# Attention, convolutional FFN, gated linear recurrence and second FFN on 512 tokens

A Trainium2 kernel in Tile, and a series of changes to it. Each change is traced through the code, then its result is given.

The kernel keeps activations transposed, features on partitions and 512 tokens along the free dimension, and computes most matrix products as three products of high and low parts, those of the streamed weights mostly made by `split`. Weights stream through `rawp`, `whp` and `wlp`, four slots each, with `next_unit` keeping two units ahead; products accumulate in four `mm` and four `pa` PSUM banks. In the attention phase a table of fractional positions built by `place` interleaves projection groups, softmax steps, transposes and value products of eight tiles, and `pe` keeps their TensorE instructions in program order. After that come `out_proj`, an FFN, the recurrent block, part of whose ScalarE work is chained by `after`, a second `out_proj` and a second FFN. Tile derives the remaining ordering from tile accesses and from slots.

## The inputs

The reference program's inputs, by name, type and shape:

~~~text
x: float32 [1, 512, 1024]
attn_norm: float32 [1, 1024]
attn_w_in: float32 [1, 1024, 3072]
attn_w_out: float32 [1, 1024, 1024]
a_q_norm: float32 [1, 64]
a_k_norm: float32 [1, 64]
b_q_norm: float32 [1, 64]
b_k_norm: float32 [1, 64]
b_sub_norm: float32 [1, 128]
b_lam_q1: float32 [1, 64]
b_lam_k1: float32 [1, 64]
b_lam_q2: float32 [1, 64]
b_lam_k2: float32 [1, 64]
rec_norm: float32 [1, 1024]
rec_w_in: float32 [1, 1024, 2048]
rec_conv_w: float32 [1, 4, 1024]
rec_conv_b: float32 [1, 1024]
rec_gate_a_w: float32 [1, 8, 128, 128]
rec_gate_a_b: float32 [1, 1024]
rec_gate_x_w: float32 [1, 8, 128, 128]
rec_gate_x_b: float32 [1, 1024]
rec_a_param: float32 [1, 1024]
rec_w_out: float32 [1, 1024, 1024]
ffn_norm: float32 [2, 1024]
ffn_w_up: float32 [2, 1024, 6144]
ffn_conv_w: float32 [2, 3, 6144]
ffn_conv_b: float32 [2, 6144]
ffn_w_down: float32 [2, 3072, 1024]
~~~

## The kernel

This version passes the check below.

~~~python
import math
from contextlib import ExitStack
from functools import partial
import numpy as np
import concourse.bass as bass
import concourse.tile as tile
from concourse import mybir
from concourse.masks import make_identity
from concourse._compat import with_exitstack
F32 = mybir.dt.float32
F32R = mybir.dt.float32r
AF = mybir.ActivationFunctionType
ALU = mybir.AluOpType
AX = mybir.AxisListType
PSUM = bass.MemoryType.PSUM
P = 128
S = 512
D = 1024
KC = D // P
NB = S // P
FF = 3072
NJ = FF // P
HD = 64
NT = 8
ORDER = (4, 5, 6, 7, 0, 1, 2, 3)
BATCHES = ((0, 1), (2,), (3,))
PLACES = dict(qk=9, sc=(12, 14, 16), tr=(18.5, 20.7, 23.5, 25.2), step=1, out=27.3, norm=29)
LAST = dict(qk=7.5, sc=(9.8, 10.5, 11.2), tr=(12.7, 13.4, 14.2, 15), step=0.35, out=16.2, norm=18)
OUT_GROUP = 0.65
TOK = 17
EARLY = 4
V_BUFS = 3
WARM = 8
EPS = 1e-6
LAM_INIT = 0.8 - 0.6 * math.exp(-0.3 * 0)
SLOPES = [float(np.float32(2.0 ** (-8.0 * (h + 1) / 12))) for h in range(12)]
C_ATTN_G = 0
C_FFN_G = (8, 16)
C_REC_G = 24
C_AQ, C_AK, C_BQ, C_BK, C_BS = 32, 33, 34, 35, 36
C_RCW = 37
C_RCB = 69
C_GAB = 77
C_GXB = 85
C_AP = 93
C_FCW = (101, 293)
C_FCB = (245, 437)
NPAR = 485
@with_exitstack
def trunk(
    ctx: ExitStack,
    tc: tile.TileContext,
    xT: bass.AP,
    par: bass.AP,
    lamv: bass.AP,
    dist: bass.AP,
    w_att: bass.AP,
    w_ao: bass.AP,
    w_up: bass.AP,
    w_dn: bass.AP,
    w_ri: bass.AP,
    w_rg: bass.AP,
    w_ro: bass.AP,
    outT: bass.AP,
):
    nc = tc.nc
    V, A, T, G = nc.vector, nc.scalar, nc.tensor, nc.gpsimd
    const = ctx.enter_context(tc.tile_pool(name="const", bufs=1))
    rawp = ctx.enter_context(tc.tile_pool(name="rawp", bufs=4))
    whp = ctx.enter_context(tc.tile_pool(name="whp", bufs=4))
    wlp = ctx.enter_context(tc.tile_pool(name="wlp", bufs=4))
    xp = ctx.enter_context(tc.tile_pool(name="xp", bufs=1))
    actp = ctx.enter_context(tc.tile_pool(name="actp", bufs=1))
    mm = ctx.enter_context(tc.tile_pool(name="mm", bufs=4, space=PSUM))
    pa = ctx.enter_context(tc.tile_pool(name="pa", bufs=4, space=PSUM))
    uid = [0]
    def nm(s):
        uid[0] += 1
        return f"{s}{uid[0]}"
    def bank(s):
        return pa.tile([P, S], F32, tag="pa", name=nm(s))
    def split(src, n=1024):
        hi = whp.tile([P, n], F32R, tag="wh", name=nm("wh"))
        A.copy(hi, src)
        lo = wlp.tile([P, n], F32R, tag="wl", name=nm("wl"))
        V.tensor_tensor(lo, src, hi.bitcast(F32), ALU.subtract)
        return hi, lo
    def load(ap, n=1024, parts=1):
        raw = rawp.tile([P, n], F32, tag="raw", name=nm("raw"))
        for i in range(parts):
            c = slice(i * n // parts, (i + 1) * n // parts)
            nc.sync.dma_start(raw[:, c], ap[:, c])
        return raw
    def wunit(ap, n=1024):
        return split(load(ap, n), n)
    def mm3(out, wh, wl, xh, xl, first, last, order=lambda ins: ins):
        order(T.matmul(out, wh, xh, start=first, stop=False))
        order(T.matmul(out, wh, xl, start=False, stop=False))
        return order(T.matmul(out, wl, xh, start=False, stop=last))
    def mean_rows(name, hi, x, lo):
        A.copy(hi, x)
        V.tensor_tensor(lo, x, hi.bitcast(F32), ALU.subtract)
        ps = bank(name)
        return ps, lambda order: (order(T.matmul(ps, ones_r, hi, start=True, stop=False)),
                                  order(T.matmul(ps, ones_r, lo, start=False, stop=True)))
    todo = []
    ready = []
    AHEAD = 2
    def prefetch(n):
        while todo and len(ready) < n:
            ready.append(wunit(*todo.pop(0)))
    def next_unit():
        prefetch(AHEAD + 1)
        return ready.pop(0)
    last_mm = [None]
    def job(xs, order=range(KC)):
        wh, wl = next_unit()
        ps = mm.tile([P, S], F32, tag="mm", name=nm("mm"))
        for i, k in enumerate(order):
            c = slice(k * P, (k + 1) * P)
            last_mm[0] = mm3(ps, wh[:, c], wl[:, c], xs[k][0], xs[k][1], i == 0, i == KC - 1)
        return ps
    A.preload_act_table_set("natural_log_exp_and_others")
    pt = const.tile([P, NPAR], F32, name="pt")
    A.dma_start(pt[:, :KC], par[:, :KC])
    ident = const.tile([P, P], F32, name="ident")
    make_identity(nc, ident)
    oneb = const.tile([P, 1], F32, name="oneb")
    V.memset(oneb, 1.0 / P)
    ones_r = const.tile([P, P], F32R, name="ones_r")
    V.tensor_copy(ones_r, oneb.to_broadcast([P, P]))
    ones = const.tile([P, P], F32, name="ones")
    V.memset(ones, 1.0 / P)
    epsb = const.tile([P, 1], F32, name="epsb")
    V.memset(epsb, EPS)
    tinyb = const.tile([P, 1], F32, name="tinyb")
    V.memset(tinyb, 1e-30)
    def col(c, n=1):
        return pt[:, c : c + n]
    def rsqrt_small(pool, v, n):
        y = pool.tile([P, n], F32, tag="rsy", name=nm("rsy"))
        A.activation(y, v, AF.Ln)
        A.activation(y, y, AF.Exp, scale=-0.5)
        t = pool.tile([P, n], F32, tag="rst", name=nm("rst"))
        V.tensor_tensor(t, y, y, ALU.mult)
        V.tensor_tensor(t, t, v, ALU.mult)
        V.tensor_scalar(t, t, -0.5, 1.5, ALU.mult, ALU.add)
        V.tensor_tensor(y, y, t, ALU.mult)
        return y
    def softplus_setup():
        sp = const.tile([P, KC], F32, name="sp")
        e = const.tile([P, KC], F32, name="sp_e")
        z = const.tile([P, KC], F32, name="sp_z")
        z2 = const.tile([P, KC], F32, name="sp_z2")
        pa = col(C_AP, KC)
        V.tensor_scalar(z, pa, -1.0, None, ALU.mult)
        V.tensor_tensor(e, pa, z, ALU.max)
        A.activation(e, e, AF.Exp, scale=-1.0)
        V.tensor_scalar(sp, z, 0.0, None, ALU.max)
        V.tensor_scalar(z2, e, 2.0, None, ALU.add)
        V.reciprocal(z2, z2)
        V.tensor_tensor(z, e, z2, ALU.mult)
        V.tensor_tensor(z2, z, z, ALU.mult)
        V.tensor_scalar(e, z2, 2.0 / 17, 2.0 / 15, ALU.mult, ALU.add)
        for n in (13, 11, 9, 7, 5, 3, 1):
            V.tensor_tensor(e, e, z2, ALU.mult)
            V.tensor_scalar(e, e, 2.0 / n, None, ALU.add)
        V.tensor_tensor(e, e, z, ALU.mult)
        V.tensor_tensor(sp, sp, e, ALU.add)
        sp8 = const.tile([P, KC], F32, name="sp8")
        V.tensor_scalar(sp8, sp, 8.0, None, ALU.mult)
        spm8 = const.tile([P, KC], F32, name="spm8")
        V.tensor_scalar(spm8, sp, -8.0, None, ALU.mult)
        return sp8, spm8
    lru = []
    with ExitStack() as actx:
        ap1 = actx.enter_context(tc.tile_pool(name="ap1", bufs=1))
        ap2 = actx.enter_context(tc.tile_pool(name="ap2", bufs=2))
        smp = actx.enter_context(tc.tile_pool(name="smp", bufs=2))
        tiny = actx.enter_context(tc.tile_pool(name="tiny", bufs=4))
        xs = []
        x_acc = [None]
        def x_split(raw, cs):
            for c in cs:
                src = raw[:, (c % 2) * S : (c % 2 + 1) * S]
                hi = xp.tile([P, S], F32R, tag=f"xh{c}", name=nm("xh"))
                last = A.activation(hi, src, AF.Copy, scale=col(C_ATTN_G + c))
                lo = xp.tile([P, S], F32R, tag=f"xl{c}", name=nm("xl"))
                V.scalar_tensor_tensor(lo, src, col(C_ATTN_G + c), hi.bitcast(F32), ALU.mult, ALU.subtract)
                xs.append((hi, lo))
            return last
        def x_square(raw, cs):
            for c in cs:
                sq = smp.tile([P, S], F32, tag="sq", name=nm("xsq"))
                A.activation(sq, raw[:, (c % 2) * S : (c % 2 + 1) * S], AF.Square)
                if c == 0:
                    x_acc[0] = sq
                else:
                    acc = smp.tile([P, S], F32, tag="sm3", name=nm("xacc"))
                    V.tensor_tensor(acc, x_acc[0], sq, ALU.add)
                    x_acc[0] = acc
        dist_a = ap1.tile([P, S], F32, tag="da", name="dist_a")
        dist_b = ap1.tile([P, S], F32, tag="db", name="dist_b")
        lnc = ap1.tile([P, S], F32, tag="lnc", name="lnc")
        rstd = const.tile([P, NB], F32, name="rstd")
        eterm = const.tile([P, NB], F32, name="eterm")
        gq = const.tile([P, 4], F32, name="gq")
        lam = const.tile([P, 1], F32, name="lam")
        def small_setup():
            nc.sync.dma_start(dist_a, dist[0])
            nc.sync.dma_start(lnc, dist[1])
            nc.sync.dma_start(dist_b, dist[2])
            lv = smp.tile([P, 4 * HD], F32, tag="sq", name="lv")
            nc.sync.dma_start(lv, lamv)
            lp = smp.tile([P, 2, HD], F32, tag="sq", name="lp")
            V.tensor_tensor(lp[:, 0], lv[:, 0:HD], lv[:, HD : 2 * HD], ALU.mult)
            V.tensor_tensor(lp[:, 1], lv[:, 2 * HD : 3 * HD], lv[:, 3 * HD :], ALU.mult)
            ls = ap1.tile([P, 2], F32, tag="ls", name="ls")
            V.tensor_reduce(ls, lp, axis=AX.X, op=ALU.add)
            A.activation(ls, ls, AF.Exp)
            V.tensor_tensor(lam, ls[:, 1:2], ls[:, 0:1], ALU.subtract)
            V.tensor_scalar(lam, lam, LAM_INIT, None, ALU.subtract)
        def q_gains():
            V.tensor_scalar(gq[:, 0:1], col(C_AQ), HD ** -0.5, None, ALU.mult)
            V.tensor_copy(gq[:, 1:2], col(C_AK))
            V.tensor_scalar(gq[:, 2:3], col(C_BQ), HD ** -0.5, None, ALU.mult)
            V.tensor_copy(gq[:, 3:4], col(C_BK))
        def token_stats(acc):
            ps = bank("tok")
            for b in range(NB):
                pe(T.matmul(ps[:, b : b + 1], acc[:, b * P : (b + 1) * P], ones[:, :1], start=True, stop=True))
            ssq = tiny.tile([P, NB], F32, tag="ssq", name="ssq")
            V.tensor_scalar(ssq, ps[:, :NB], P / D, EPS, ALU.mult, ALU.add)
            y = rsqrt_small(tiny, ssq, NB)
            V.tensor_copy(rstd, y)
            V.tensor_scalar(eterm, ssq, EPS, None, ALU.mult)
        CW = 3 * P
        setup_mark = [None]
        tiles = [{} for _ in ORDER]
        def pe(ins):
            return tc.keep_in_program_order(ins)
        def first_tile():
            xr = [ap2.tile([P, 13 * P], F32, tag=("pth", "ptl")[u % 2], name=nm("xr"))[:, : 2 * S] for u in range(4)]
            wr = [rawp.tile([P, 2 * CW], F32, tag="raw", name=nm("raw")) for u in range(4)]
            for u in range(4):
                for j in range(2 if u == 0 else 1):
                    cx, cw = (slice(j * S, (j + 1) * S), slice(j * CW, (j + 1) * CW)) if u == 0 else (slice(None),) * 2
                    nc.sync.dma_start(xr[u][:, cx], xT[u][:, cx])
                    nc.sync.dma_start(wr[u][:, cw], w_att[ORDER[0], u][:, cw])
            nc.sync.dma_start(pt[:, KC:], par[:, KC:])
            units = []
            for u in range(4):
                if u:
                    x_split(xr[u], (2 * u, 2 * u + 1))
                    units.append(split(wr[u], 2 * CW))
                    with tc.issue_after(last.ins):
                        x_square(xr[u - 1], (2 * u - 2, 2 * u - 1))
                    continue
                wh = whp.tile([P, 2 * CW], F32R, tag="wh", name=nm("wh"))
                wl = wlp.tile([P, 2 * CW], F32R, tag="wl", name=nm("wl"))
                for j in range(2):
                    cw = slice(j * CW, (j + 1) * CW)
                    last = x_split(xr[0], (j,))
                    with tc.issue_after(last.ins):
                        last = A.copy(wh[:, cw], wr[0][:, cw])
                    V.tensor_tensor(wl[:, cw], wr[0][:, cw], wh[:, cw].bitcast(F32), ALU.subtract)
                units.append((wh, wl))
            x_square(xr[3], (6, 7))
            return units
        def group(n, u, b):
            t = tiles[n]
            if b == 0:
                if u == 0:
                    t["banks"] = [mm.tile([P, S], F32, tag="mm", name=nm("pj")) for _ in range(NB)]
                if n == 0:
                    if u == 0:
                        t["units"] = first_tile()
                    t["w"] = t["units"][u]
                    prefetch(min(u, 2))
                else:
                    t["w"] = next_unit()
            wh, wl = t["w"]
            tb = slice(b * P, (b + 1) * P)
            o = t["banks"][b][:, :CW]
            for j in range(2):
                k = 2 * u + j
                cw = slice(j * CW, (j + 1) * CW)
                pe(T.matmul(o, xs[k][0][:, tb], wh[:, cw], start=k == 0, stop=False))
                pe(T.matmul(o, xs[k][1][:, tb], wh[:, cw], start=False, stop=False))
                pe(T.matmul(o, xs[k][0][:, tb], wl[:, cw], start=False, stop=k == KC - 1))
            if u == 3:
                with tc.high_priority():
                    evacuate(n, b)
                    if n:
                        scale_v(n, b, t["banks"][b][:, 2 * P : CW])
        def evacuate(n, b):
            t = tiles[n]
            if b == 0:
                t["raw"] = ap2.tile([P, NB, 2, P], F32, tag="raw", name=nm("qkraw"))
                t["v"] = ap2.tile([P, NB, 2 * P], F32R, tag="v", name=nm("v"), bufs=V_BUFS)
                if n == 0:
                    t["vraw"] = smp.tile([P, S], F32, tag="t", name=nm("vraw"), bufs=1)
            pj = t["banks"][b]
            A.copy(t["raw"][:, b].rearrange("p i e -> p (i e)"), pj[:, : 2 * P])
            if n == 0:
                A.copy(t["vraw"][:, b * P : (b + 1) * P], pj[:, 2 * P : CW])
        def scale_v(n, b, v):
            t = tiles[n]
            v4 = t["v"][:, b].rearrange("p (x y e) -> p x y e", x=2, y=2)
            vh, vl = (v4[:, :, 0], v4[:, :, 1]) if ORDER[n] < 4 else (v4[:, 0], v4[:, 1])
            r = rstd[:, b : b + 1]
            vv = v.rearrange("p (s e) -> p s e", s=2)
            A.activation(vh, vv, AF.Copy, scale=r)
            setup_mark[0] = V.scalar_tensor_tensor(vl, vv, r, vh.bitcast(F32), ALU.mult, ALU.subtract)
        def first_stats():
            token_stats(x_acc[0])
            for b in range(NB):
                scale_v(0, b, tiles[0]["vraw"][:, b * P : (b + 1) * P])
        def qk_square(n, half):
            raw = tiles[n]["raw"]
            if half == 0:
                tiles[n]["ms"] = tiny.tile([P, NB, 4], F32, tag="ms", name=nm("ms"))
            bs = slice(2 * half, 2 * half + 2)
            tag, bufs = ("o", 1) if n < 6 else ("sq", 2)
            sq = smp.tile([P, 2, 2 * P], F32, tag=tag, name=nm("sq"), bufs=bufs)
            A.activation(sq.rearrange("p b e -> p (b e)"), raw[:, bs].rearrange("p b i e -> p (b i e)"), AF.Square)
            V.tensor_reduce(tiles[n]["ms"][:, bs], sq.rearrange("p b (g e) -> p b g e", g=4), axis=AX.X, op=ALU.add)
        def qk_norm(n):
            raw, ms = tiles[n]["raw"], tiles[n]["ms"]
            V.scalar_tensor_tensor(ms, ms, 1.0 / HD, eterm.unsqueeze(2).to_broadcast([P, NB, 4]), ALU.mult, ALU.add)
            f = rsqrt_small(tiny, ms.rearrange("p b g -> p (b g)"), 4 * NB)
            for half in range(2):
                rv = raw[:, 2 * half : 2 * half + 2].rearrange("p b i (h e) -> p (b i h) e", h=2)
                V.tensor_tensor(rv, rv, f[:, 8 * half : 8 * half + 8].unsqueeze(2).to_broadcast([P, 8, HD]), ALU.mult)
        def qk_transpose(n):
            raw = tiles[n]["raw"]
            res = tiles[n]["qk"] = []
            for i in range(2):
                ps = bank("qkt")
                for b in range(NB):
                    pe(T.transpose(ps[:, b * P : (b + 1) * P], raw[:, b, i], ident))
                g = gq[:, (0 if ORDER[n] < 4 else 2) + i :][:, 0:1]
                hi = ap2.tile([P, S], F32R, tag=f"qh{i}", name=nm("qh"))
                A.activation(hi, ps, AF.Copy, scale=g)
                lo = ap2.tile([P, S], F32R, tag=f"ql{i}", name=nm("ql"))
                V.scalar_tensor_tensor(lo, ps, g, hi.bitcast(F32), ALU.mult, ALU.subtract)
                res.append((hi, lo))
        oT = {}
        def where(n):
            return LAST if n == NT - 1 else PLACES
        def head_bias(h):
            bt = ap2.tile([P, S], F32, tag="bias", name=nm("bias"))
            if h < 8:
                V.scalar_tensor_tensor(bt, dist_a, -SLOPES[h], lnc, ALU.mult, ALU.add)
            else:
                V.tensor_scalar(bt, dist_b, -SLOPES[h], None, ALU.mult)
            return bt
        def products(qk, blocks):
            (qh, ql), (kh, kl) = qk
            banks = (bank("S"), bank("S"))
            res, at = {}, 0
            for i in blocks:
                n = (i + 1) * P
                qs = slice(i * P, (i + 1) * P)
                for j, (q, k) in enumerate(((qh, kh), (ql, kh), (qh, kl))):
                    for s in range(2):
                        hs = slice(s * HD, (s + 1) * HD)
                        pe(T.matmul(banks[s][:, at : at + n], q[hs, qs], k[hs, :n], start=j == 0, stop=j == 2))
                for s in range(2):
                    res[s, i] = banks[s][:, at : at + n]
                at += n
            return res
        def softmax_row(ps, i, bt):
            n = (i + 1) * P
            e = smp.tile([P, n], F32, tag=f"sm{i}", name=nm("sm"))
            mx = tiny.tile([P, 1], F32, tag="mx", name=nm("mx"))
            V.tensor_tensor_reduce(out=e[:, :n], in0=ps, in1=bt[:, S - n :], scale=-1.0, scalar=3e38,
                                   op0=ALU.add, op1=ALU.min, accum_out=mx)
            sm = tiny.tile([P, 1], F32, tag="sum", name=nm("sum"))
            A.activation(e[:, :n], e[:, :n], AF.Exp, scale=-1.0, bias=mx, accum_out=sm)
            V.reciprocal(sm, sm)
            return e, sm
        def transposed(e, i, pth, ptl):
            ps = bank("pt")
            for b in range(i + 1):
                pe(T.transpose(ps[:, b * P : (b + 1) * P], e[:, b * P : (b + 1) * P], ident))
            src = ps[:, : (i + 1) * P].rearrange("p (b q) -> p b q", q=P)
            sl = slice(i, i + 3 * i + 1, 3)
            A.copy(pth[:, sl], src)
            V.tensor_tensor(ptl[:, sl], src, pth[:, sl].bitcast(F32), ALU.subtract)
        def pv(out, v, pth, ptl, s=None):
            for b in range(NB):
                ph = pth[:, 4 * b : 3 * b + NB].rearrange("p b q -> p (b q)")
                pl = ptl[:, 4 * b : 3 * b + NB].rearrange("p b q -> p (b q)")
                q = slice(b * P, S)
                first, last = b == 0, b == NB - 1
                if s is None:
                    pe(T.matmul(out[:, q], v[:, b, :P], ph, start=first, stop=False))
                    pe(T.matmul(out[:, q], v[:, b, :P], pl, start=False, stop=False))
                    pe(T.matmul(out[:, q], v[:, b, P:], ph, start=False, stop=last))
                else:
                    c = s * P
                    if not first:
                        pe(T.matmul(out[:HD, q], v[:, b, c : c + HD], pl, start=False, stop=False))
                    pe(T.matmul(out[:, q], v[:, b, c : c + P], ph, start=first, stop=last))
                    if first:
                        pe(T.matmul(out[:HD, q], v[:, b, c : c + HD], pl, start=False, stop=False))
        def pt_tiles():
            return (ap2.tile([P, 13, P], F32R, tag="pth", name=nm("pth")),
                    ap2.tile([P, 13, P], F32R, tag="ptl", name=nm("ptl")))
        def o_tiles(p):
            hi = actp.tile([P, S], F32R, tag=f"ah{p}", name=nm("oh"))
            lo = actp.tile([P, S], F32R, tag=f"al{p}", name=nm("ol"))
            oT[p] = (hi, lo)
            return hi, lo
        def attn_a(n):
            p = ORDER[n]
            st = {}
            def sc(blocks):
                if blocks[0] == 0:
                    st["b"] = [head_bias(2 * p + s) for s in range(2)]
                rows = products(tiles[n]["qk"], blocks)
                for i in blocks:
                    for s in range(2):
                        e, r = softmax_row(rows[s, i], i, st["b"][s])
                        A.activation(e, e, AF.Copy, scale=r)
                        st["e", s, i] = e
            def tr(s, i):
                if i == 0:
                    st["pt", s] = pt_tiles()
                transposed(st["e", s, i], i, *st["pt", s])
            def out(s):
                ps = bank("O")
                pv(ps, tiles[n]["v"], *st["pt", s], s)
                if s == 0:
                    st["o"] = smp.tile([P, S], F32, tag="o", name=nm("o"), bufs=1)
                    st["t"] = smp.tile([P, S], F32, tag="t", name=nm("t"), bufs=1)
                lo_half, own = ((ps[HD:], slice(0, HD)), (ps[:HD], slice(HD, P)))[s]
                A.copy(st["t"][own], lo_half)
                V.tensor_tensor(st["o"][own], ps[own], st["t"][own], ALU.add)
                if s == 1:
                    hi, lo = o_tiles(p)
                    A.copy(hi, st["o"])
                    V.tensor_tensor(lo, st["o"], hi.bitcast(F32), ALU.subtract)
            at = where(n)
            steps = [(g, partial(sc, b)) for g, b in zip(at["sc"], BATCHES)]
            steps += [(g + s * at["step"], partial(tr, s, i)) for i, g in enumerate(at["tr"]) for s in range(2)]
            return steps + [(at["out"] + s * at["step"], partial(out, s)) for s in range(2)]
        def attn_b(n):
            p = ORDER[n]
            st = {}
            def sc(blocks):
                if blocks[0] == 0:
                    st["b"] = head_bias(4 + p)
                rows = products(tiles[n]["qk"], blocks)
                for i in blocks:
                    for c in range(2):
                        st[i, c] = softmax_row(rows[c, i], i, st["b"])
                        if c == 0:
                            e0, r0 = st[i, 0]
                            A.activation(e0, e0, AF.Copy, scale=r0)
                        else:
                            (e0, _), (e1, r1) = st[i, 0], st[i, 1]
                            V.tensor_tensor(r1, r1, lam, ALU.mult)
                            V.scalar_tensor_tensor(e0, e1, r1, e0, ALU.mult, ALU.add)
            def tr(i):
                if i == 0:
                    st["pt"] = pt_tiles()
                transposed(st[i, 0][0], i, *st["pt"])
            def out():
                o_ps = bank("O")
                pv(o_ps, tiles[n]["v"], *st["pt"])
                st["o"] = smp.tile([P, S], F32, tag="sq", name=nm("ob"))
                A.copy(st["o"], o_ps)
                sq = smp.tile([P, S], F32, tag="sm3", name=nm("obsq"))
                A.activation(sq, o_ps, AF.Square)
                hi = smp.tile([P, S], F32R, tag="sq", name=nm("obh"))
                lo = smp.tile([P, S], F32R, tag="t", name=nm("obl"), bufs=1)
                st["ms"] = mean_rows("obms", hi, sq, lo)
            def norm():
                o = st["o"]
                ps, products_of = st["ms"]
                products_of(pe)
                y = smp.tile([P, S], F32, tag="sm3", name=nm("oby"))
                A.activation(y, ps, AF.Ln, bias=epsb)
                A.activation(y, y, AF.Exp, scale=-0.5)
                t = smp.tile([P, S], F32, tag="sq", name=nm("obt"))
                V.tensor_tensor(t, y, y, ALU.mult)
                V.scalar_tensor_tensor(t, ps, EPS, t, ALU.add, ALU.mult)
                V.tensor_scalar(t, t, -0.5 * (1.0 - LAM_INIT), 1.5 * (1.0 - LAM_INIT), ALU.mult, ALU.add)
                V.tensor_tensor(y, y, t, ALU.mult)
                V.scalar_tensor_tensor(o, o, col(C_BS), y, ALU.mult, ALU.mult)
                hi, lo = o_tiles(p)
                A.copy(hi, o)
                V.tensor_tensor(lo, o, hi.bitcast(F32), ALU.subtract)
            at = where(n)
            steps = [(g, partial(sc, b)) for g, b in zip(at["sc"], BATCHES)]
            steps += [(g, partial(tr, i)) for i, g in enumerate(at["tr"])]
            return steps + [(at["out"], out), (at["norm"], norm)]
        early = []
        def early_out(m, k0, k1):
            if k0 == 0:
                early.append((mm.tile([P, S], F32, tag="mm", name=nm("mm")), next_unit()))
            ps, (wh, wl) = early[m]
            for i in range(k0, k1):
                k = ORDER[i]
                c = slice(k * P, (k + 1) * P)
                mm3(ps, wh[:, c], wl[:, c], *oT[k], i == 0, i == NT - 1, pe)
        warm = bank("warm")
        for _ in range(WARM):
            pe(T.matmul(warm[:, :P], ones, ones, start=True, stop=True))
        todo.extend((w_att[p, u], 2 * CW) for p in ORDER[1:] for u in range(4))
        todo.extend((w_ao[m],) for m in range(KC))
        line = [partial(group, n, u, b) for n in range(NT) for u in range(4) for b in range(NB)]
        line += [partial(early_out, m, k, k + 1) for m in range(EARLY) for k in range(NT - 2)]
        line += [partial(early_out, m, NT - 2, NT - 1) for m in range(EARLY)]
        at = {}
        here = np.cumsum([0.0] + [1.0] * (16 * NT) + [OUT_GROUP] * (len(line) - 16 * NT))
        def place(g, f):
            at.setdefault(int(np.searchsorted(here, g, side="right")) - 1, []).append((g, f))
        def urgent(f, *args):
            with tc.high_priority():
                f(*args)
        def setup():
            with tc.issue_after(setup_mark[0].ins):
                q_gains()
                small_setup()
                lru.extend(softplus_setup())
        place(TOK, partial(urgent, first_stats))
        place(TOK + 1, setup)
        for n in range(NT):
            end = 16 * n + 15
            place(end - 2, partial(urgent, qk_square, n, 0))
            place(end, partial(urgent, qk_square, n, 1))
            place(end + 0.1 if n else TOK + 0.1, partial(urgent, qk_norm, n))
            place(end + where(n)["qk"], partial(qk_transpose, n))
            for g, f in (attn_a if ORDER[n] < 4 else attn_b)(n):
                place(end + g, f)
        for g in range(max(len(line), max(at) + 1)):
            if g < len(line):
                line[g]()
            for _, f in sorted(at.get(g, ()), key=lambda e: e[0]):
                f()
    gen = ctx.enter_context(tc.tile_pool(name="gen", bufs=1))
    tmp = ctx.enter_context(tc.tile_pool(name="tmp", bufs=2))
    h = [gen.tile([P, S], F32, tag=f"h{c}", name=f"h{c}") for c in range(KC)]
    state = {}
    def norm_chunk(c, gcol):
        hi = xp.tile([P, S], F32R, tag=f"xh{c}", name=nm("xh"))
        A.activation(hi, h[c], AF.Copy, scale=col(gcol + c))
        lo = xp.tile([P, S], F32R, tag=f"xl{c}", name=nm("xl"))
        V.scalar_tensor_tensor(lo, h[c], col(gcol + c), hi.bitcast(F32), ALU.mult, ALU.subtract)
        if c == 0:
            state["xs"] = []
            state["acc"] = tmp.tile([P, S], F32, tag="acc", name=nm("acc"), bufs=1)
            A.activation(state["acc"], h[c], AF.Square)
        else:
            sq = tmp.tile([P, S], F32, tag="sq", name=nm("sq"), bufs=2)
            state["sq"] = A.activation(sq, h[c], AF.Square)
            V.tensor_tensor(state["acc"], state["acc"], sq, ALU.add)
        state["xs"].append((hi, lo))
    def norm_finish():
        with tc.issue_after(state["sq"].ins):
            A.preload_act_table_set("natural_log_exp_and_others")
        acc = state["acc"]
        hi = tmp.tile([P, S], F32R, tag="sq", name=nm("nh"), bufs=2)
        lo = tmp.tile([P, S], F32R, tag="sq", name=nm("nl"), bufs=2)
        ps, products_of = mean_rows("nrm", hi, acc, lo)
        products_of(lambda ins: ins)
        y = tmp.tile([P, S], F32, tag="rs", name=nm("rs"), bufs=1)
        A.activation(y, ps, AF.Ln, scale=P / D, bias=epsb)
        A.activation(y, y, AF.Exp, scale=-0.5)
        v = tmp.tile([P, S], F32, tag="sq", name=nm("rv"), bufs=2)
        V.tensor_scalar(v, ps, P / D, EPS, ALU.mult, ALU.add)
        t = tmp.tile([P, S], F32, tag="sq", name=nm("rt"), bufs=2)
        V.tensor_tensor(t, y, y, ALU.mult)
        V.tensor_tensor(t, t, v, ALU.mult)
        V.tensor_scalar(t, t, -0.5, 1.5, ALU.mult, ALU.add)
        V.tensor_tensor(y, y, t, ALU.mult)
        state["rs"] = y
        return state["xs"]
    def conv(ps, taps, wcol, stride, bcol, width):
        u = tmp.tile([P, S], F32, tag="us", name=nm("us"), bufs=3)
        V.tensor_tensor(u, ps, state["rs"], ALU.mult)
        c = tmp.tile([P, S], F32, tag="cv", name=nm("cv"), bufs=4)
        A.activation(c, u, AF.Identity, scale=col(wcol + (taps - 1) * stride), bias=col(bcol))
        for d in range(1, taps):
            V.scalar_tensor_tensor(c[:, d:], u[:, : S - d], col(wcol + (taps - 1 - d) * stride), c[:, d:],
                                   ALU.mult, ALU.add)
        return c
    def ffn(l, nxt, last):
        xs = state["xs"]
        def up(grp):
            acts = []
            for q in range(8):
                j = grp * 8 + q
                ug = job(xs)
                if grp == 0 and q == 0:
                    norm_finish()
                cg = conv(ug, 3, C_FCW[l] + j, 48, C_FCB[l] + j, 48)
                A.activation(cg, cg, AF.Gelu_apprx_tanh)
                uv = job(xs)
                cv = conv(uv, 3, C_FCW[l] + NJ + j, 48, C_FCB[l] + NJ + j, 48)
                V.tensor_tensor(cg, cg, cv, ALU.mult)
                pool, t = (gen, "g") if grp == 1 else (actp, "a")
                hi = pool.tile([P, S], F32R, tag=f"{t}h{q}", name=nm("fh"))
                A.copy(hi, cg)
                lo = pool.tile([P, S], F32R, tag=f"{t}l{q}", name=nm("fl"))
                V.tensor_tensor(lo, cg, hi.bitcast(F32), ALU.subtract)
                acts.append((hi, lo))
            return acts
        def down(grp, acts):
            for m in range(KC):
                ps = job(acts)
                for t in (slice(0, S // 2), slice(S // 2, S)) if last and grp == 2 and m == KC - 1 else (slice(0, S),):
                    V.tensor_tensor(h[m][:, t], ps[:, t], h[m][:, t], ALU.add)
                    if last and grp == 2:
                        (A if t.start else nc.sync).dma_start(outT[m * P : (m + 1) * P, t], h[m][:, t])
                if grp == 2 and not last:
                    norm_chunk(m, nxt)
        a0 = up(0)
        a1 = up(1)
        down(0, a0)
        a2 = up(2)
        down(1, a1)
        down(2, a2)
    def out_proj(xs, resid, nxt, order=range(KC), begun=()):
        for m in range(KC):
            if m < len(begun):
                ps, (wh, wl) = begun[m]
                k = order[-1]
                c = slice(k * P, (k + 1) * P)
                mm3(ps, wh[:, c], wl[:, c], *xs[k], False, True)
            else:
                ps = job(xs, order)
            V.tensor_tensor(h[m], ps, resid(m), ALU.add)
            norm_chunk(m, nxt)
    xr_t = {}
    def x_resid(m):
        if m % 2 == 0:
            xr_t[0] = load(xT[m // 2])
        return xr_t[0][:, (m % 2) * S : (m % 2 + 1) * S]
    def ffn_units(l):
        for u, g in ((0, None), (1, 0), (2, 1), (None, 2)):
            if u is not None:
                todo.extend((w_up[l, 16 * u + q],) for q in range(16))
            if g is not None:
                todo.extend((w_dn[l, g, m],) for m in range(KC))
    ffn_units(0)
    todo.extend((w_ri[n],) for n in range(2 * KC))
    todo.extend((w_ro[m],) for m in range(KC))
    ffn_units(1)
    out_proj(oT, x_resid, C_FFN_G[0], ORDER, early)
    ffn(0, C_REC_G, False)
    sp8, spm8 = lru
    xs = state["xs"]
    def gate_unit(g):
        raw = load(w_rg[g])
        res = []
        for b in range(2):
            src = raw[:, b * S : (b + 1) * S]
            hi = actp.tile([P, S], F32R, tag=f"ah{4 * b + 2 * g}", name=nm("gwh"))
            A.copy(hi, src)
            lo = actp.tile([P, S], F32R, tag=f"ah{4 * b + 2 * g + 1}", name=nm("gwl"))
            V.tensor_tensor(lo, src, hi.bitcast(F32), ALU.subtract)
            res.append((hi, lo))
        return res
    gw = [gate_unit(0), gate_unit(1)]
    rr, tt, uu, gg = {}, {}, {}, {}
    mark = [None]
    def after(f):
        with ExitStack() as st:
            if mark[0] is not None:
                st.enter_context(tc.issue_after(mark[0].ins))
            mark[0] = f()
    def lru_in(n):
        ps = job(xs)
        if n == 0:
            norm_finish()
        xr = conv(ps, 4, C_RCW + n, 8, C_RCB + n, 8)
        xh = tmp.tile([P, S], F32R, tag="xrh", name=nm("xrh"), bufs=3)
        A.copy(xh, xr)
        xl = tmp.tile([P, S], F32R, tag="xrl", name=nm("xrl"), bufs=3)
        V.tensor_tensor(xl, xr, xh.bitcast(F32), ALU.subtract)
        return xr, xh, xl
    def lru_gates(n, xr, xh, xl):
        c = slice(n % 4 * P, (n % 4 + 1) * P)
        pr = bank("pr")
        pi = bank("pi")
        with tc.issue_after(last_mm[0].ins):
            for ps, g in ((pr, gw[0]), (pi, gw[1])):
                mm3(ps, g[n // 4][0][:, c], g[n // 4][1][:, c], xh, xl, True, True)
        r = rr[n] = gen.tile([P, S], F32, tag=f"gl{n}", name=nm("r"))
        u = uu[n] = actp.tile([P, S], F32, tag=f"al{n}", name=nm("u"))
        t = tt[n] = gen.tile([P, S], F32, tag=f"gh{n}", name=nm("t"))
        def act():
            A.activation(r, pr, AF.Sigmoid, bias=col(C_GAB + n))
            A.activation(u, pi, AF.Sigmoid, bias=col(C_GXB + n))
            return A.activation(t, r, AF.Tanh, scale=sp8[:, n : n + 1])
        after(act)
        V.tensor_tensor(u, u, xr, ALU.mult)
    def lru_decay(ns):
        def decay():
            for n in ns:
                last = A.activation(rr[n], rr[n], AF.Exp, scale=spm8[:, n : n + 1])
                a2 = tmp.tile([P, S], F32, tag="sq", name=nm("a2"), bufs=2)
                A.activation(a2, rr[n], AF.Square)
                V.scalar_tensor_tensor(tt[n], a2, 1.0, tt[n], ALU.add, ALU.mult)
            return last
        def root():
            for n in ns:
                last = A.activation(tt[n], tt[n], AF.Sqrt, bias=tinyb)
            return last
        after(decay)
        after(root)
    def lru_scan(n):
        V.tensor_tensor(uu[n], uu[n], tt[n], ALU.mult)
        V.tensor_tensor_scan(uu[n], rr[n], uu[n], 0.0, ALU.mult, ALU.add)
    def gate_in(n):
        ps = job(xs)
        g = gg[n] = actp.tile([P, S], F32, tag=f"ah{n}", name=nm("gate"))
        V.tensor_tensor(g, ps, state["rs"], ALU.mult)
    ins = []
    for n in range(KC):
        ins.append(lru_in(n))
        if n > 1:
            lru_gates(n - 2, *ins[n - 2])
        if n == KC // 2 + 1:
            lru_decay(range(KC // 2))
        if n > KC // 2 + 1:
            lru_scan(n - KC // 2 - 2)
    for n in range(2):
        gate_in(n)
        lru_gates(KC - 2 + n, *ins[KC - 2 + n])
        lru_scan(KC // 2 - 2 + n)
    lru_decay(range(KC // 2, KC))
    for n in range(2, KC):
        gate_in(n)
        if n < 6:
            lru_scan(KC // 2 + n - 2)
    hg = []
    def gelu():
        for n in range(KC):
            last = A.activation(gg[n], gg[n], AF.Gelu_apprx_tanh)
            V.tensor_tensor(uu[n], uu[n], gg[n], ALU.mult)
            hi = gen.tile([P, S], F32R, tag=f"gh{n}", name=nm("gh"))
            A.copy(hi, uu[n])
            lo = gen.tile([P, S], F32R, tag=f"gl{n}", name=nm("gl"))
            V.tensor_tensor(lo, uu[n], hi.bitcast(F32), ALU.subtract)
            hg.append((hi, lo))
        return last
    after(gelu)
    out_proj(hg, lambda m: h[m], C_FFN_G[1])
    ffn(1, None, True)
def _dist():
    d = np.arange(P)[:, None] + (S - P) - np.arange(S)[None, :]
    c = ((d >= 0) & (d <= 128)).astype(np.int64) + ((d >= 0) & (d % 4 == 0)) + ((d >= 0) & (d % 16 == 0))
    da = np.where(c > 0, d, 1e32)
    lc = np.where(c > 0, np.log(np.maximum(c, 1)), 0.0)
    db = np.where(d >= 0, d, 1e32)
    return np.stack([da, lc, db]).astype(np.float32)
def _chunks(v):
    return np.asarray(v).reshape(-1, P).T
def _layout(i):
    x = np.asarray(i["x"])[0]
    par = np.concatenate(
        [_chunks(i["attn_norm"]), _chunks(i["ffn_norm"]), _chunks(i["rec_norm"])]
        + [np.tile(np.asarray(i[k])[0], 2)[:, None] for k in ("a_q_norm", "a_k_norm", "b_q_norm", "b_k_norm")]
        + [_chunks(i["b_sub_norm"]), _chunks(i["rec_conv_w"]), _chunks(i["rec_conv_b"]),
           _chunks(i["rec_gate_a_b"]), _chunks(i["rec_gate_x_b"]), _chunks(i["rec_a_param"])]
        + [c for l in range(2) for c in (_chunks(i["ffn_conv_w"][l]), _chunks(i["ffn_conv_b"][l]))],
        axis=1)
    assert par.shape == (P, NPAR)
    lamv = np.broadcast_to(
        np.concatenate([np.asarray(i[k])[0] for k in ("b_lam_q1", "b_lam_k1", "b_lam_q2", "b_lam_k2")]),
        (P, 4 * HD))
    w = np.asarray(i["attn_w_in"])[0].reshape(4, 2, P, 6, 4, P)
    w = w.reshape(4, 2, P, 2, 3, 4, P).transpose(3, 5, 0, 2, 1, 4, 6)
    w_att = w.reshape(NT, 4, P, 2 * 3 * P)
    def m_tiles(w):
        w = np.asarray(w)
        n = w.shape[1] // P
        return w.reshape(KC, P, n, P).transpose(2, 1, 0, 3).reshape(n, P, KC * P)
    up = np.stack([m_tiles(i["ffn_w_up"][l]).reshape(2, NJ, P, KC * P).transpose(1, 0, 2, 3).reshape(2 * NJ, P, -1)
                   for l in range(2)])
    dn = np.stack([np.stack([m_tiles(np.asarray(i["ffn_w_down"][l])[g * D : (g + 1) * D]) for g in range(3)])
                   for l in range(2)])
    ri = m_tiles(i["rec_w_in"][0])
    ri = np.concatenate([ri[KC:], ri[:KC]])
    rg = np.stack([np.asarray(i[k])[0].transpose(1, 0, 2).reshape(P, -1) for k in ("rec_gate_a_w", "rec_gate_x_w")])
    xT = x.T.reshape(4, 2, P, S).transpose(0, 2, 1, 3).reshape(4, P, 2 * S)
    return dict(xT=xT, par=par, lamv=lamv, dist=_dist(), w_att=w_att, w_ao=m_tiles(i["attn_w_out"][0]),
                w_up=up, w_dn=dn, w_ri=ri, w_rg=rg, w_ro=m_tiles(i["rec_w_out"][0]))
def kernel(**inputs):
    import concourse.bacc as _bacc
    import concourse.tile as _tile
    from concourse import mybir as _mybir
    from concourse.bass_utils import run_bass_kernel_spmd as _run
    nc = _bacc.Bacc("TRN2", target_bir_lowering=False, num_devices=1)
    arrays, args = {}, []
    for name, a in _layout(inputs).items():
        a = np.ascontiguousarray(a)
        arrays[f"in_{name}_dram"] = a
        args.append(nc.dram_tensor(f"in_{name}_dram", a.shape, _mybir.dt.from_np(a.dtype), kind="ExternalInput").ap())
    out = nc.dram_tensor("out_dram", (D, S), _mybir.dt.float32, kind="ExternalOutput").ap()
    with _tile.TileContext(nc) as tc:
        trunk(tc, *args, out)
    r = _run(nc, [arrays], core_ids=[0])
    return np.ascontiguousarray(r.results[0]["out_dram"].T)[None]
~~~

## The check

Each version is built for the chip and then run in the instruction-level simulator with its race detector on. The run must end, and the outputs must be finite and agree with the reference within bounds. A version can fail by a data race (a PSUM bank conflict among them), a semaphore race, a deadlock, NaN or inf, wrong values, a read of memory that it has not written, or a refusal by the build. The simulator fills memory that was never written with NaN and refuses most reads of bytes that still belong to an earlier tile. Tile gives a tile its slot at its first write; tiles of one tag take their slots in the order in which the code first writes them, while other ready work may be reordered; a deadlock over slots is found when the kernel is built.

## Change 1, to the kernel above

This one passes the check and is taken as given; a later change starts from it.

~~~diff
--- before.py
+++ after.py
@@ -321,7 +321,7 @@
             if half == 0:
                 tiles[n]["ms"] = tiny.tile([P, NB, 4], F32, tag="ms", name=nm("ms"))
             bs = slice(2 * half, 2 * half + 2)
-            tag, bufs = ("o", 1) if n < 6 else ("sq", 2)
+            tag, bufs = ("o", 1) if n < 2 or ORDER[n - 2] >= 4 else ("sq", 2)
             sq = smp.tile([P, 2, 2 * P], F32, tag=tag, name=nm("sq"), bufs=bufs)
             A.activation(sq.rearrange("p b e -> p (b e)"), raw[:, bs].rearrange("p b i e -> p (b i e)"), AF.Square)
             V.tensor_reduce(tiles[n]["ms"][:, bs], sq.rearrange("p b (g e) -> p b g e", g=4), axis=AX.X, op=ALU.add)
~~~

## Change 2, to the kernel above

~~~diff
--- before.py
+++ after.py
@@ -630,7 +630,7 @@
                 ps, (wh, wl) = begun[m]
                 k = order[-1]
                 c = slice(k * P, (k + 1) * P)
-                mm3(ps, wh[:, c], wl[:, c], *xs[k], False, True)
+                mm3(ps, wh[:, c], wl[:, c], *xs[k], False, True, tc.keep_in_program_order)
             else:
                 ps = job(xs, order)
             V.tensor_tensor(h[m], ps, resid(m), ALU.add)
~~~

The change passes `tc.keep_in_program_order` to the `mm3` call that finishes each begun tile in `out_proj`. Two things are to be checked: whether `oT[ORDER[-1]]` depends on no matmul that the kept order places after these products, and whether each `ps` in `begun` is completed and released so that later `job` calls obtain their `mm` slots.

`out_proj` receives `ORDER` as `order`, so `k = order[-1]` is 3, the tile with `n` of 7, an `attn_a` tile. Its `oT[3]` is written in `out(1)`, placed at 127 + 16.2 + 0.35 = 143.55, from two banks filled by `pv` through `pe`. The loop over `line` ends before `out_proj` is called. The twelve finishing products thus stand behind every earlier kept matmul, and every matmul that `oT[3]` needs stands in front of them.

`early_out` gives each of the four begun tiles `i` from 0 to 6, 21 products with `start` only at `i == 0`. The finishing `mm3`, with `first` False and `last` True, adds three, making 24. These products need no new slot: `ps`, `wh` and `wl` are already held.

`V.tensor_tensor(h[m], ps, resid(m), ALU.add)` is the last reader of each `ps`. The begun tiles fill all four `mm` slots and all four `whp` slots. The products and add for `m` of 0 free one of each: the `whp` slot goes to the prefetched `w_ao[4]` and the `mm` slot to `job` at `m` of 4, and the rest follow in the same order.

Verdict: it passes the check.

Result: the version passed the check.

## Change 3, on top of change 2

~~~diff
--- before.py
+++ after.py
@@ -389,22 +389,24 @@
             A.copy(pth[:, sl], src)
             V.tensor_tensor(ptl[:, sl], src, pth[:, sl].bitcast(F32), ALU.subtract)
         def pv(out, v, pth, ptl, s=None):
-            for b in range(NB):
-                ph = pth[:, 4 * b : 3 * b + NB].rearrange("p b q -> p (b q)")
-                pl = ptl[:, 4 * b : 3 * b + NB].rearrange("p b q -> p (b q)")
+            def product(b, v_cols, p, rows, start, stop):
                 q = slice(b * P, S)
-                first, last = b == 0, b == NB - 1
-                if s is None:
-                    pe(T.matmul(out[:, q], v[:, b, :P], ph, start=first, stop=False))
-                    pe(T.matmul(out[:, q], v[:, b, :P], pl, start=False, stop=False))
-                    pe(T.matmul(out[:, q], v[:, b, P:], ph, start=False, stop=last))
-                else:
-                    c = s * P
-                    if not first:
-                        pe(T.matmul(out[:HD, q], v[:, b, c : c + HD], pl, start=False, stop=False))
-                    pe(T.matmul(out[:, q], v[:, b, c : c + P], ph, start=first, stop=last))
-                    if first:
-                        pe(T.matmul(out[:HD, q], v[:, b, c : c + HD], pl, start=False, stop=False))
+                rhs = p[:, 4 * b : 3 * b + NB].rearrange("p b q -> p (b q)")
+                pe(T.matmul(out[rows, q], v[:, b, v_cols], rhs, start=start, stop=stop))
+            every, hi, lo = slice(0, P), slice(0, P), slice(P, 2 * P)
+            if s is None:
+                for b in range(NB):
+                    product(b, hi, pth, every, b == 0, False)
+                    product(b, lo, pth, every, False, False)
+                for b in range(NB):
+                    product(b, hi, ptl, every, False, b == NB - 1)
+            else:
+                both, high = slice(s * P, (s + 1) * P), slice(s * P, s * P + HD)
+                for b in range(NB - 1):
+                    product(b, both, pth, every, b == 0, False)
+                for b in range(NB):
+                    product(b, high, ptl, slice(0, HD), False, False)
+                product(NB - 1, both, pth, every, False, True)
         def pt_tiles():
             return (ap2.tile([P, 13, P], F32R, tag="pth", name=nm("pth")),
                     ap2.tile([P, 13, P], F32R, tag="ptl", name=nm("ptl")))
@@ -624,6 +626,13 @@
         a2 = up(2)
         down(1, a1)
         down(2, a2)
+    def begin(xs):
+        wh, wl = next_unit()
+        ps = mm.tile([P, S], F32, tag="mm", name=nm("mm"))
+        for k in range(KC - 1):
+            c = slice(k * P, (k + 1) * P)
+            mm3(ps, wh[:, c], wl[:, c], *xs[k], k == 0, False, tc.keep_in_program_order)
+        return ps, (wh, wl)
     def out_proj(xs, resid, nxt, order=range(KC), begun=()):
         for m in range(KC):
             if m < len(begun):
@@ -707,11 +716,12 @@
                 A.activation(a2, rr[n], AF.Square)
                 V.scalar_tensor_tensor(tt[n], a2, 1.0, tt[n], ALU.add, ALU.mult)
             return last
+        after(decay)
+    def lru_root(ns):
         def root():
             for n in ns:
                 last = A.activation(tt[n], tt[n], AF.Sqrt, bias=tinyb)
             return last
-        after(decay)
         after(root)
     def lru_scan(n):
         V.tensor_tensor(uu[n], uu[n], tt[n], ALU.mult)
@@ -720,24 +730,29 @@
         ps = job(xs)
         g = gg[n] = actp.tile([P, S], F32, tag=f"ah{n}", name=nm("gate"))
         V.tensor_tensor(g, ps, state["rs"], ALU.mult)
+    half = KC // 2
     ins = []
     for n in range(KC):
         ins.append(lru_in(n))
         if n > 1:
             lru_gates(n - 2, *ins[n - 2])
-        if n == KC // 2 + 1:
-            lru_decay(range(KC // 2))
-        if n > KC // 2 + 1:
-            lru_scan(n - KC // 2 - 2)
+        if n == half + 1:
+            lru_decay(range(half))
+        if n == half + 2:
+            lru_root(range(half))
+        if n > half + 1:
+            lru_scan(n - half - 2)
     for n in range(2):
         gate_in(n)
         lru_gates(KC - 2 + n, *ins[KC - 2 + n])
-        lru_scan(KC // 2 - 2 + n)
-    lru_decay(range(KC // 2, KC))
+        lru_scan(half - 2 + n)
+    lru_decay(range(half, KC))
     for n in range(2, KC):
         gate_in(n)
+        if n == 2:
+            lru_root(range(half, KC))
         if n < 6:
-            lru_scan(KC // 2 + n - 2)
+            lru_scan(half + n - 2)
     hg = []
     def gelu():
         for n in range(KC):
@@ -750,7 +765,7 @@
             hg.append((hi, lo))
         return last
     after(gelu)
-    out_proj(hg, lambda m: h[m], C_FFN_G[1])
+    out_proj(hg, lambda m: h[m], C_FFN_G[1], begun=[begin(hg) for _ in range(2)])
     ffn(1, None, True)
 def _dist():
     d = np.arange(P)[:, None] + (S - P) - np.arange(S)[None, :]
~~~

The change reorders the products in `pv`, splits `lru_root` from `lru_decay`, and starts two recurrent output tiles through a new `begin`. Two things are to be checked: whether the units and `mm` tiles held by `begin` can be released without waiting on work ordered behind them, and whether each `lru_scan(n)` follows the `lru_root` that writes `tt[n]`.

`begin` runs twice before `out_proj`. The first call pops `w_ro[0]` while `next_unit` prefetches `w_ro[2]`; the second pops `w_ro[1]` and prefetches `w_ro[3]`. That makes four units for four `whp` slots, and two of four `mm` slots. The kept order is 21 products for each begun tile over `k` of 0 to 6, then three with `k` of 7 at `m` of 0 and three at `m` of 1. They read `hg`, which `gelu` fills earlier. The add into `h[m]` frees each `ps`. `w_ro[4]`, first loaded by `job` at `m` of 2, needs the slot of `w_ro[0]`, freed by products already in front.

`lru_root(range(half))` is called at `n` of 6, after the decay at 5 and just before `lru_scan(0)`; scans 1, 2 and 3 come later. `lru_root(range(half, KC))` is called at `n` of 2 of the last loop, before `lru_scan(4)`. Each scan reads `tt[n]` behind its root.

`pv` still issues 12 products, or 8 per head, opened by one full-width `start` at `b` of 0.

Verdict: it passes the check.

Result: the version passed the check.

## Change 4, on top of change 1

~~~diff
--- before.py
+++ after.py
@@ -22,7 +22,7 @@
 NJ = FF // P
 HD = 64
 NT = 8
-ORDER = (4, 5, 6, 7, 0, 1, 2, 3)
+ORDER = (4, 0, 5, 1, 6, 2, 7, 3)
 BATCHES = ((0, 1), (2,), (3,))
 PLACES = dict(qk=9, sc=(12, 14, 16), tr=(18.5, 20.7, 23.5, 25.2), step=1, out=27.3, norm=29)
 LAST = dict(qk=7.5, sc=(9.8, 10.5, 11.2), tr=(12.7, 13.4, 14.2, 15), step=0.35, out=16.2, norm=18)
@@ -624,13 +624,20 @@
         a2 = up(2)
         down(1, a1)
         down(2, a2)
+    def begin(xs):
+        wh, wl = next_unit()
+        ps = mm.tile([P, S], F32, tag="mm", name=nm("mm"))
+        for k in range(KC - 1):
+            c = slice(k * P, (k + 1) * P)
+            mm3(ps, wh[:, c], wl[:, c], *xs[k], k == 0, False, tc.keep_in_program_order)
+        return ps, (wh, wl)
     def out_proj(xs, resid, nxt, order=range(KC), begun=()):
         for m in range(KC):
             if m < len(begun):
                 ps, (wh, wl) = begun[m]
                 k = order[-1]
                 c = slice(k * P, (k + 1) * P)
-                mm3(ps, wh[:, c], wl[:, c], *xs[k], False, True)
+                mm3(ps, wh[:, c], wl[:, c], *xs[k], False, True, tc.keep_in_program_order)
             else:
                 ps = job(xs, order)
             V.tensor_tensor(h[m], ps, resid(m), ALU.add)
~~~

The change interleaves the two head kinds in `ORDER`, adds an uncalled `begin`, and keeps the finishing products of `out_proj` in program order. Two things are to be checked: whether the `sm3` slots taken by `softmax_row` and by `attn_b`'s `out` and `norm` free up without a cycle through `pe`, and whether `oT[ORDER[NT - 2]]` is written before `early_out` reads it.

`smp` has `bufs=2`, and its tag `sm3` serves, besides `acc` in `x_square`, `softmax_row` at `i` of 3, `obsq` in `attn_b`'s `out` and `oby` in `norm`. Tile 6 is now `p` of 7, an `attn_b` tile, and tile 7 is `p` of 3, an `attn_a` tile. Tile 7's `sc` of block 3 is placed at 127 + 11.2 = 138.2, tile 6's `out` at 111 + 27.3 = 138.3 and its `norm` at 140, and tile 7's `tr(0, 3)` and `tr(1, 3)` at 142 and 142.35.

Two `e` tiles of tile 7 therefore take both slots before `obsq` is first written. They leave only after their transposes, which `pe` keeps behind `products_of(pe)` in tile 6's `norm`. Those products read `obh` and `obl`, computed from `obsq`. `obsq` waits for a slot, the slots for the transposes, the transposes for the products, and the products for `obsq`.

`oT[ORDER[6]]` is written by that `norm` at line entry 146, and `early_out(m, 6, 7)` starts at 152. The code order is right, but `norm` never gets its input. The four begun units keep all `whp` slots, and later weight loads stall behind them.

Verdict: it deadlocks.

Result: the version deadlocked.

~~~text
DeadlockException: Deadlock detected!
Tile wh616_2795 (needed by I-2796, InstTensorCopy from kernel.py::84) is waiting for a slot of tag 'wh' of pool 'whp' (bufs=4); all of that tag's slots are held by wh538_2465, wh570_2601, wh597_2710, wh605_2746.
Tile raw697_3129 (needed by I-3130, InstDMACopy from kernel.py::92) is waiting for a slot of tag 'raw' of pool 'rawp' (bufs=4); all of that tag's slots are held by raw615_2793, raw661_2943, raw683_3085, raw690_3108.
Tile obsq653_2923 (needed by I-2924, InstActivation from kernel.py::476) is waiting for a slot of tag 'sm3' of pool 'smp' (bufs=2); all of that tag's slots are held by sm645_2894, sm648_2901.
If the tiles on a line above must be live at the same time, raise bufs= for their tag or give some of them another tag.
  line 813, in kernel: with _tile.TileContext(nc) as tc:
~~~
